# A change to a kernel

A Trainium2 kernel in raw Bass. Each change is traced through the code before it is run; then its result is given, and at the end why.

## The inputs

From the reference program:

~~~python
D_MODEL = 2048
BATCH = 1
SEQ = 256
DEPTH = 1
NSA_HEADS = 16
NSA_GROUPS = 4
NSA_HEADS_PER_GROUP = NSA_HEADS // NSA_GROUPS
NSA_HEAD_DIM = 64
NSA_ROPE_DIM = NSA_HEAD_DIM // 4
CMP_BLOCK = 32
CMP_STRIDE = 16
CMP_HIDDEN = 256
SEL_BLOCK = 64
SEL_TOPK = 16
WINDOW = 512
N_NSA_BRANCHES = 3
MLA_HEADS = 16
MLA_Q_RANK = 512
MLA_KV_RANK = 256
MLA_NOPE_DIM = 64
MLA_ROPE_DIM = 32
MLA_V_DIM = 64
PEER_HEADS = 8
PEER_N_KEYS = 128
PEER_N_EXPERTS = PEER_N_KEYS * PEER_N_KEYS
PEER_QUERY_DIM = 256
PEER_TOPK = 16
PEER_TOKEN_BLOCK = 128
N_BRANCHES = 2
ROPE_THETA = 500000.0
NORM_EPS = 1e-6
Q_BLOCK = 128
SEL_Q_BLOCK = 32
NEG_INF = -1e30
FORCE_BONUS = 1e4
IN_SIZES = (NSA_HEADS * NSA_HEAD_DIM,
            N_NSA_BRANCHES * 2 * NSA_GROUPS * NSA_HEAD_DIM,
            N_NSA_BRANCHES * NSA_HEADS,
            MLA_Q_RANK,
            MLA_KV_RANK,
            MLA_ROPE_DIM,
            N_BRANCHES * D_MODEL)
IN_COLS = sum(IN_SIZES)
~~~

The reference program's inputs, by name, type and shape:

~~~text
x: float32 [1, 256, 2048]
c: float32 [1, 2048]
positions: int32 [1, 256]
ada_w: float32 [1, 2048, 12288]
ada_b: float32 [1, 12288]
attn_pre_g: float32 [1, 2048]
attn_post_g: float32 [1, 2048]
w_in: float32 [1, 2048, 7504]
cmp_pe: float32 [1, 2, 32, 64]
cmp_w1: float32 [1, 2, 2048, 256]
cmp_b1: float32 [1, 2, 256]
cmp_w2: float32 [1, 2, 256, 64]
mla_q_norm_g: float32 [1, 512]
mla_w_q_up: float32 [1, 512, 1536]
mla_kv_norm_g: float32 [1, 256]
mla_w_kv_up: float32 [1, 256, 2048]
w_branch_nsa: float32 [1, 1024, 2048]
w_branch_mla: float32 [1, 1024, 2048]
w_out: float32 [1, 2048, 2048]
ffn_pre_g: float32 [1, 2048]
ffn_post_g: float32 [1, 2048]
peer_w_q: float32 [1, 2048, 2048]
peer_sub_keys: float32 [1, 8, 2, 128, 128]
peer_u: float32 [1, 16384, 2048]
peer_v: float32 [1, 16384, 2048]
~~~

## The kernel

This version passes the check below. Parts that the changes do not touch are left out, as marked.

~~~python
from contextlib import ExitStack
import numpy as np
import concourse.bass as bass
from concourse import mybir
ALU = mybir.AluOpType
ACT = mybir.ActivationFunctionType
AX_X = mybir.AxisListType.X
F32 = mybir.dt.float32
F32R = mybir.dt.float32r
I32 = mybir.dt.int32
U32 = mybir.dt.uint32
P = 128
D = 2048
SEQ = 256
NT = SEQ // P
KD = D // P
NC = 512
HEADS, GROUPS, HD = 16, 4, 64
# ... lines 19 to 32 left out
EPS = 1e-6
# ... lines 34 to 36 left out
PH, NK, TOPK = 8, 128, 16
RING = 8
BATCH = 4
# ... lines 40 to 46 left out
class Chain:
    def __init__(self, eng, sem):
        self.eng, self.sem, self.n, self.i, self.step = eng, sem, 0, None, 0
    def did(self, ins):
        ins.then_inc(self.sem, 1)
        self.n += 1
        return ins
    def wait(self):
        self.eng.wait_ge(self.sem, self.n if self.i is None else self.i * self.step + self.n)
    def link(self, ins):
        self.did(ins)
        self.wait()
# ... lines 59 to 63 left out
def build(nc, x, c, positions, ada_w, ada_b, attn_pre_g, attn_post_g, w_in, cmp_pe, cmp_w1, cmp_b1, cmp_w2,
          mla_q_norm_g, mla_w_q_up, mla_kv_norm_g, mla_w_kv_up, w_branch_nsa, w_branch_mla, w_out,
          ffn_pre_g, ffn_post_g, peer_w_q, peer_sub_keys, peer_u, peer_v, out):
    mod_dram = nc.dram_tensor("mod_rows", [4, D], F32).ap()
# ... lines 68 to 77 left out
    with ExitStack() as ctx:
        def sem(name):
            return ctx.enter_context(nc.semaphore(name))
        KW = 256
        AR, WR, PR, GR, ER, FR, ACCR, IR, SR, TR = 16, 32, 27, 32, 32, 32, 8, 8, 6, 4
        total = AR + WR + PR + GR + ER + FR + ACCR + IR + SR + TR
        arena_at = -(-nc.sbuf_base // 32) * 32
        arena = ctx.enter_context(nc.sbuf_tensor("arena", [P, total * KW], F32))
        o_a = 0
        o_w = o_a + AR * KW
        o_p = o_w + WR * KW
        o_g = o_p + PR * KW
        o_e = o_g + GR * KW
        o_f = o_e + ER * KW
        o_c = o_f + FR * KW
        o_i = o_c + ACCR * KW
        o_s = o_i + IR * KW
        o_t = o_s + SR * KW
        def at(off, *dims):
            n = int(np.prod(dims))
            v = arena[:, off:off + n]
            names = ["a", "b", "c", "d", "e"][:len(dims)]
            if len(dims) > 1:
                v = v.rearrange("p (" + " ".join(names) + ") -> p " + " ".join(names), **dict(zip(names, dims)))
            return v
# ... lines 103 to 125 left out
        cmpH = at(o_g + 10 * KW, 2, 2, GROUPS * NCMP)
        qg_row = at(o_g + 11 * KW, MQ)
        kvg_row = at(o_g + 13 * KW, MKV)
        csc = at(o_g + 14 * KW, NT * HEADS, NCMP)
        Pc = at(o_g + 18 * KW, NT, HEADS, 32)
        w2k = at(o_g + 22 * KW, 2, 2, HD)
        w2v = at(o_g + 23 * KW, 2, HD)
        lat_junk = at(o_g + 24 * KW, MQ)
        vc = at(o_g + 30 * KW, GROUPS, HD)
        krst = at(o_g + 31 * KW, NT, MD)
        qT = at(o_e + 16 * KW, PAIRS, SEQ)
        kT = at(o_e + 24 * KW, 2, GROUPS, SEQ)
        qm = at(o_e + 16 * KW, NT, HEADS * MD)
        kvm = at(o_p, NT, HEADS * 2 * MN)
        s_prob = at(o_s, 2, 384)
        probT = at(o_s + 3 * KW, 2, 384)
        PcT = at(o_t, GROUPS, SEQ)
        mT = at(o_t, 2, 4, P)
        oT_hi, oT_lo = split_at("oT_hi", o_f, 16, SEQ), split_at("oT_lo", o_f + 16 * KW, 16, SEQ)
        SPLIT = 4
        w_raw = split_at("w_raw", o_w, SPLIT, 2, NC, dt=F32)
        w_lo = split_at("w_lo", o_w, SPLIT, 2, NC)
        w_hi = split_at("w_hi", o_w + 16 * KW, SPLIT, 2, NC)
# ... lines 149 to 164 stand in the diff
        sst = at(o_t, 2, NK)
        stmp = at(o_t + KW, 2 * NK)
        cand = at(o_t, TOPK, TOPK)
        onehot = at(o_t + 2 * KW, 2, TOPK, TOPK)
        diag = [at(o_s + P * i, P) for i in range(8)]
        sq_junk = at(o_p + 24 * KW, NC)
        slot_off = ([o_w + 8 * KW * i for i in range(4)] + [o_p + 8 * KW * i for i in range(3)] + [o_c]
                    + [o_e + 8 * KW * i for i in range(4)]
                    + [o_f + 8 * KW * i for i in range(3)] + [o_i])
        Urow = [at(o, D) for o in slot_off[:RING]]
        Vrow = [at(o, D) for o in slot_off[RING:2 * RING]]
        def sb(name, shape, dt=F32):
            return ctx.enter_context(nc.sbuf_tensor(name, shape, dt))
        ident = sb("ident", [P, P])
# ... lines 179 to 190 left out
        msq = sb("msq", [P, 16])
        rstd = sb("rstd", [P, 16])
# ... lines 193 to 201 left out
        eps = sb("eps", [P, 1])
        ysq = sb("ysq", [P, NT, D // NC])
# ... lines 204 to 222 left out
        PS = ctx.enter_context(nc.psum_tensor("PS", [P, 8, 512], F32))
        dve_done, pool_done = sem("dve_done"), sem("pool_done")
        dve_passed, pool_passed = sem("dve_passed"), sem("pool_passed")
        x_in, x2_in, small_in, rows_in, consts = sem("x_in"), sem("x2_in"), sem("small_in"), sem("rows_in"), sem("consts")
# ... lines 227 to 229 left out
        mod_ready, mod_stored = sem("mod_ready"), sem("mod_stored")
# ... lines 231 to 234 left out
        msq_ready, root_ready = sem("msq_ready"), sem("root_ready")
# ... lines 236 to 254 left out
        krst_ready, kr_in, kr_out, qm_roped, mt_in, mt_out = (
            sem("krst_ready"), sem("kr_in"), sem("kr_out"), sem("qm_roped"), sem("mt_in"), sem("mt_out"))
        row_in, rows_f_in, last_row_in = sem("row_in"), sem("rows_f_in"), sem("last_row_in")
        ones_gain, modrow_in = sem("ones_gain"), sem("modrow_in")
# ... lines 259 to 267 stand in the diff
        u_in = [sem(f"u_in{i}") for i in range(RING)]
# ... lines 269 to 275 stand in the diff
        CH_FIRST, QTRS = 2, D // NC
        CH_QUP, CH_KVUP, CH_GATE = HEADS * MD // NC, HEADS * 2 * MN // NC, 8
        TAIL0 = len(MAIN) * NC
        TAIL = GM0 - TAIL0
# ... lines 280 to 284 left out
        AHEAD = 3
        W_OUT = W_BR + 4 * 8
        W_PQ = W_OUT + 4 * 8
# ... lines 288 to 290 left out
        TR_AT, TR_LAST, SK_AT = 4, 6, 4
# ... lines 292 to 294 left out
        RMS_X, RMS_LAT, RMS_Y, RMS_X1, RMS_F = 0, 2, 6, 8, 10
# ... lines 296 to 309 left out
        def _(sp):
            for t in range(NT):
                sp.dma_start(X0[:, t, :], x_v[:, t, :]).then_inc(x_in, 16)
            def load(m, src, cols=NC):
                if m >= WSLOTS:
                    sp.wait_ge(w_used, m - WSLOTS + 1)
                sp.dma_start(wring[:, m % WSLOTS, :, 0:cols], src).then_inc(w_landed[m % WSLOTS], 16)
# ... lines 317 to 319 left out
            for m in range(CH_FIRST * 8):
                q, c_, h = m // 4, m // 2 % 2, m % 2
                if m % 4 == 0 and q < 2:
                    sp.wait_ge(ada_used, 2 + 7 * q)
# ... lines 324 to 326 left out
            for k in range(8):
                m = W_CMP + k
                sp.wait_ge(w_used, m - WSLOTS + 1)
# ... lines 330 to 343 left out
            def load_split(m, src):
                sp.wait_ge(w_used, m - SPLIT + 1)
                sp.dma_start(w_raw[:, m % SPLIT, :, :], src).then_inc(split_in[m % SPLIT], 16)
            sp.wait_ge(w_used, W_BR)
            for n in range(4):
# ... lines 349 to 352 left out
                if n == 0:
                    sp.wait_ge(ada_cols, 2 * QTRS + 4)
                    sp.wait_ge(mod_stored, 16)
                    sp.dma_start(gate_a_row, mod_dram[0, :].partition_broadcast(P)).then_inc(row_in, 16)
            for n in range(4):
                for k in range(8):
                    load_split(W_OUT + 8 * n + k, wo_v[:, 2 * k:2 * k + 2, n * NC:(n + 1) * NC])
# ... lines 360 to 373 stand in the diff
                sp.dma_start(out_v[:, t, :], X[:, t, :]).then_inc(out_stored, 16)
            sp.wait_ge(out_stored, 16 * NT)
        @block.gpsimd
        def _(pool):
            ch = Chain(pool, pool_done)
            def ada_first(n):
# ... lines 380 to 382 left out
                pool.dma_start(ada_ring[:, n % ADA_SLOTS, :].rearrange("p (j n) -> p j n", j=4),
                               ada_v[:, 4 * j:4 * j + 4, seg * D + q * NC:seg * D + (q + 1) * NC]).then_inc(
                    ada_in[n % ADA_SLOTS], 16)
            def ada_row(r):
                seg, j = 2 + r // KD, r % KD
                pool.wait_ge(ada_used, ROW0 - 3 + r if r < KD + 2 else ROW0 - 1 + r)
                pool.dma_start(ada_ring[:, ada_slot(r)[0], :], ada_v[:, j, seg * D:(seg + 1) * D]).then_inc(
# ... lines 390 to 392 left out
            pool.memset(ident[:, :], 0.0).then_inc(pool_done, 1)
# ... lines 394 to 398 left out
            ch.wait()
# ... lines 400 to 411 left out
            def twice(dst, src, ready):
                for copy in range(2):
                    pool.tensor_copy(dst[:, :, copy, :], src.rearrange("p (g d) -> p g d", g=GROUPS)).then_inc(ready, 1)
# ... lines 415 to 422 left out
            pool.wait_ge(rope_ready, 3)
            for b in range(2):
                k0 = KV0 + (b + 1) * 2 * GROUPS * HD
                for t in range(NT):
# ... lines 427 to 435 stand in the diff
                pool.tensor_copy(idx_now[:, now, :], idx_next[:, :]).then_inc(idx_taken, 1)
                pool.wait_ge(idx_taken, u + 2)
                pool.sem_inc(pool_passed, 1)
                for b in range(TOPK // BATCH):
                    for tab, ring, free, landed in ((u_tab, Urow, u_free, u_in), (v_tab, Vrow, v_free, v_in)):
                        pool.wait_ge(free, u * TOPK + (b + 1) * BATCH)
                        pool.sem_inc(pool_passed, 1)
                        for e in range(b * BATCH, (b + 1) * BATCH):
                            pool.indirect_dma_start(
# ... lines 445 to 451 stand in the diff
        @block.scalar
        def _(act):
            with nc.allow_non_contiguous_dma("a few hundred words"):
                act.dma_start(ccol[:, :], c.rearrange("o (p j) -> (o p) j", p=P)).then_inc(c_in, 16)
            act.dma_start(shift_row, ada_b[0, 0:D].partition_broadcast(P)).then_inc(first_rows_in, 16)
            act.dma_start(scale_row, ada_b[0, D:2 * D].partition_broadcast(P)).then_inc(first_rows_in, 16)
# ... lines 458 to 464 left out
            def root(n, col, cnt):
                act.wait_ge(msq_ready, n)
                nc.scalar.activation(rstd[:, col:col + cnt], msq[:, col:col + cnt], ACT.Sqrt).then_inc(root_ready, 1)
            def bank_out(n, dst):
                act.wait_ge(tr_done, n + 1)
                nc.scalar.copy(dst, PS[:, 4 + n % 4, :].rearrange("p (a b) -> p a b", b=P)).then_inc(tr_out[0], 1)
            root(1, RMS_X, NT)
            for n in range(0, TB_H, 2):
                bank_out(n, hT[:, 2 * n:2 * n + 4, 0:P])
            def chunk_out(n, used, dst, out_sem):
# ... lines 475 to 487 left out
            def mod_store(k):
                act.wait_ge(mod_ready, k + 1)
                act.dma_start(mod_dram[k, :].rearrange("(k n) -> k n", k=4), mod_sb[k:P:32, :]).then_inc(mod_stored, 16)
# ... lines 491 to 497 left out
            for copy in range(2):
                act.dma_start(w2k[:, :, copy, :], w2_v[:, 0, :, :]).then_inc(rows_in, 16)
            act.dma_start(w2v, w2_v[:, 1, :, :]).then_inc(rows_in, 16)
            act.wait_ge(ones_gain, 2)
            for k in range(4):
                act.dma_start(mod_bias[k:P:32, :],
                              ada_b[0, (2 + k) * D:(3 + k) * D].rearrange("(k n) -> k n", k=4)).then_inc(modrow_in, 16)
# ... lines 505 to 510 left out
            nc.scalar.copy(cmp_cols[:, :], PS[:, 4, 0:36]).then_inc(cmpcols_ready, 1)
            main_out(2, W_C2 + 8)
            for b in range(4):
                act.wait_ge(kt2_in, b + 1)
                nc.scalar.copy(KT2[HD:P, b // 2, 2 * (b % 2):2 * (b % 2) + 2, 0:SEQ - 1],
                               PS[HD:P, 4 + b, :].rearrange("p (g t) -> p g t", g=2)[:, :, 1:SEQ]).then_inc(kt2_ready, 1)
            main_out(3, W_C3 + 8)
            for s in range(2):
                act.wait_ge(w_used, W_CMP + 4 * (s + 1))
                for h in range(2):
                    ins = nc.scalar.activation(cmpH[:, s, h, :], PS[:, 4 + 2 * s + h, 0:GROUPS * NCMP], ACT.Gelu_apprx_tanh,
                                               bias=cmp_cols[:, 32 + 2 * s + h:33 + 2 * s + h])
# ... lines 523 to 539 left out
            nc.scalar.activation(csc, csc, ACT.Exp, scale=NSA_SCALE).then_inc(cexp_ready, 1)
            chunk_out(7, gate_tile(0) + 8, lambda t: gates_v[:, t, 0:NC], pj_out)
            act.wait_ge(lat_in, 1)
            nc.scalar.copy(cqT[:, :, 0:P], PS[:, 6, :].rearrange("p (a b) -> p a b", b=P)).then_inc(lat_act, 1)
            act.wait_ge(lat_in, 3)
            nc.scalar.copy(ckvT.rearrange("p j t -> p (j t)"), PS[:, 0, :]).then_inc(lat_act, 1)
            act.wait_ge(pct_in, 1)
            nc.scalar.copy(PcT[:, 0:2, :].rearrange("p g t -> p (g t)"), PS[:, 4, :]).then_inc(pct_act, 1)
            def softmax_exp(n, scale):
                act.wait_ge(nmax_ready, n + 1)
                for t in range(NT):
                    lo, hi = (0, P) if t == 0 else (P, 3 * P)
                    ins = nc.scalar.activation(s_prob[:, n % 2, lo:hi], s_prob[:, n % 2, lo:hi], ACT.Exp,
                                               bias=nmax[:, n % 2, t:t + 1], scale=scale,
                                               accum_out=ssum[:, n % 2, t:t + 1])
                ins.then_inc(exp_done, 1)
            def probs_out(n):
# ... lines 557 to 559 left out
                nc.scalar.copy(probT[:, n % 2, :], PS[:, 2 + n % 2, 0:384]).then_inc(pt_out, 1)
            def pair_out(p):
                act.wait_ge(weighed, 4 * (p + 1) if p < PAIRS else NSA_UNITS + 2 * (p - PAIRS + 1))
                nc.scalar.copy(oT_hi[:, p, :], PS[:, 4, 0:SEQ]).then_inc(o_hi, 1)
# ... lines 564 to 580 left out
            for r in range(2):
                nc.scalar.copy(mT[MN:MD, r, 2:4, :].rearrange("p a b -> p (a b)"), PS[MN:MD, 5, 0:SEQ]).then_inc(kr_out, 1)
            def heads_out(n):
# ... lines 584 to 587 left out
                nc.scalar.copy(mT[0:MN, n % 2, 2:4, :].rearrange("p a b -> p (a b)"), PS[0:MN, 5, SEQ:2 * SEQ]).then_inc(
# ... lines 589 to 605 left out
            def w_high(m):
                act.wait_ge(split_in[m % SPLIT], 16 * ((m - W_BR) // SPLIT + 1))
                nc.scalar.copy(w_hi[:, m % SPLIT, :, :], w_raw[:, m % SPLIT, :, :]).then_inc(hi_ready, 1)
            def merged_high(c_):
                act.wait_ge(mtr_in, c_ + 1)
                for t in range(NT):
                    nc.scalar.copy(mergedT_hi[:, 4 * c_:4 * c_ + 4, t * P:(t + 1) * P],
                                   PS[:, 4 * (c_ % 2) + t, :].rearrange("p (a b) -> p a b", b=P)).then_inc(mtr_hi, 1)
# ... lines 614 to 625 stand in the diff
            for c_ in range(4):
                for m in range(AHEAD, AHEAD + 8):
                    w_high(W_BR + 8 * c_ + m)
                    if c_ and m == TR_AT + AHEAD - 1:
# ... lines 630 to 634 left out
            act.wait_ge(eps_ready, 1)
            nc.scalar.activation(msq[:, 15:16], eps[:, :], ACT.Sqrt)
            for n in range(4):
                for m in range(AHEAD, AHEAD + 8):
# ... lines 639 to 673 stand in the diff
            fetch(PS[:, 0, 0:2 * NK])
            for n in range(8):
                act.wait_ge(sc_in, n + 1)
                nc.scalar.copy(scores[:, n // 4, 2 * (n % 4):2 * (n % 4) + 2, :],
# ... lines 678 to 680 left out
            def gate_exp(u):
                act.wait_ge(top_ready, u + 1)
                nc.scalar.activation(gate_e[:, :], top[:, 2, :], ACT.Exp, bias=gate_s[:, 0:1],
                                     accum_out=gate_s[:, 1:2]).then_inc(gexp_ready, 1)
            def unit(u, last=False):
# ... lines 686 to 688 left out
                for b in range(TOPK // BATCH):
                    cols = slice(b * BATCH, (b + 1) * BATCH)
                    act.wait_ge(u_free, u * TOPK + (RING + (b + 1) * BATCH))
                    nc.scalar.activation(act_g[:, cols], dots[:, cols], ACT.Gelu_apprx_tanh).then_inc(gelu_ready, 1)
# ... lines 693 to 695 left out
                    act.wait_ge(coef_ready, u * 4 + (b + 1))
                    for e in range(b * BATCH, (b + 1) * BATCH):
                        nc.scalar.activation(diag[e % 8], ident[:, :], ACT.Copy,
                                             scale=coef[:, e:e + 1]).then_inc(diag_ready, 1)
# ... lines 700 to 720 stand in the diff
                pe.wait_ge(w_landed[m % WSLOTS], 16 * (m // WSLOTS + 1))
            def transposes(n, srcs):
                if n >= 4:
                    pe.wait_ge(tr_out[n % 2], n // 2 - 1)
                for k, s in enumerate(srcs):
                    r = s.shape[0]
                    ins = nc.tensor.transpose(PS[0:s.shape[1], 4 + n % 4, k * P:k * P + r], s, ident[0:r, 0:r])
# ... lines 728 to 730 left out
            def split_product(dst, a_hi, a_lo, b_hi, b_lo, start, stop):
                nc.tensor.matmul(dst, a_hi, b_hi, start=start, stop=False)
                nc.tensor.matmul(dst, a_hi, b_lo, start=False, stop=False)
                return nc.tensor.matmul(dst, a_lo, b_hi, start=False, stop=stop)
            def products(bank, m, w, k, lhs, ktiles, cols=NC):
                kk = 2 * w + k
                for t in range(NT):
                    ins = nc.tensor.matmul(PS[:, bank + t, 0:cols], lhs[:, kk, t * P:(t + 1) * P],
                                           wring[:, m % WSLOTS, k, 0:cols], start=(kk == 0), stop=(kk == ktiles - 1))
                return ins
            def chunk(bank, m, lhs, ktiles, cols=NC):
# ... lines 742 to 779 left out
            nc.tensor.transpose(PS[:, 4, 0:36], cmp_rows[:, :], ident[0:36, 0:36]).then_inc(cmprow_in, 1)
# ... lines 781 to 843 left out
            for odd in range(2):
                half = slice(HD * odd, HD * odd + HD)
# ... lines 846 to 892 left out
            def weigh(n, head, v, first, last):
                dst = PS[HD * (head % 2):HD * (head % 2) + HD, 4, :]
# ... lines 895 to 904 left out
            for n in range(NSA_UNITS + 2):
                if n % 16 == 0 and n < NSA_UNITS:
                    column_sums(n // 16)
                if n < NSA_UNITS:
                    h, b = n // 2, n % 2
                    half = slice(HD * (h % 2), HD * (h % 2) + HD)
# ... lines 911 to 991 left out
            for c_ in range(4):
# ... lines 993 to 995 left out
                for w in range(8):
# ... lines 997 to 1000 left out
                    for k in range(2):
                        for t in range(NT):
                            kk = 2 * (w % 4) + k
                            j, cols = 2 * w + k, slice(t * P, (t + 1) * P)
# ... lines 1005 to 1010 left out
            for n in range(4):
                if n >= 2:
                    pe.wait_ge(y_sq1, n - 1)
                    pe.wait_ge(y_mul0, n - 1)
                for w in range(8):
                    m = W_OUT + 8 * n + w
                    if n == 0 and w == TR_LAST:
                        turn_merged(3)
                        pe.wait_ge(mtr_lo, 2 * 4)
                    if n == 2 and w == SK_AT:
                        pe.wait_ge(sk_in, 16)
                        for b in range(4):
                            for k in range(4):
                                ins = nc.tensor.transpose(PS[:, 4 + b, k * P:(k + 1) * P], sk_raw[:, 4 * b + k, :], ident[:, :])
                            ins.then_inc(sk_tr, 1)
                    split_tile_ready(m)
                    for k in range(2):
                        for t in range(NT):
                            kk, cols = 2 * w + k, slice(t * P, (t + 1) * P)
                            ins = split_product(PS[:, 2 * (n % 2) + t, :], mergedT_hi[:, kk, cols],
                                                mergedT_lo[:, kk, cols], w_hi[:, m % SPLIT, k, :],
# ... lines 1032 to 1047 stand in the diff
                if n >= 2:
                    pe.wait_ge(q_out, n - 1)
                for w in range(8):
# ... lines 1051 to 1061 stand in the diff
                                                   start=False, stop=(kk == KD - 1))
                    ins.then_inc(w_used, 1)
            pe.wait_ge(q_out, 4)
            for n in range(8):
                t = n // 4
                for k in range(4):
                    hp = 4 * (n % 4) + k
                    ins = nc.tensor.matmul(PS[:, n, k * NK:(k + 1) * NK], qryT[:, hp, t * P:(t + 1) * P], skT[:, hp, :],
# ... lines 1070 to 1072 left out
            def unit(u, bank):
                for e in range(TOPK):
                    pe.wait_ge(v_in[e % RING], u * 32 + 16 * (e // RING + 1))
                    pe.wait_ge(diag_ready, u * TOPK + (e + 1))
                    for k in range(4):
                        ins = nc.tensor.matmul(PS[:, bank + k, :], diag[e % 8], Vrow[e % RING][:, k * NC:(k + 1) * NC],
# ... lines 1079 to 1081 left out
            for bank in range(8):
                nc.tensor.matmul(PS[:, bank, :], zeros, scores[:, 0, 0:2, :].rearrange("p h n -> p (h n)"),
# ... lines 1084 to 1088 left out
        def _(dve):
            v = nc.vector
            ch = Chain(dve, dve_done)
# ... lines 1092 to 1094 left out
            for k, (s, n) in enumerate(((u_free, RING), (v_free, RING))):
                v.memset(msq[:, k:k + 1], 0.0).then_inc(s, n)
            v.memset(rstd[:, 0:1], 0.0).then_inc(idx_taken, 1)
# ... lines 1098 to 1100 left out
            def inverse_root(n, col, cnt):
                dve.wait_ge(root_ready, n)
                link(v.reciprocal(rstd[:, col:col + cnt], rstd[:, col:col + cnt]))
            v.memset(eps[:, :], EPS).then_inc(eps_ready, 1)
# ... lines 1105 to 1108 left out
            ins.then_inc(msq_ready, 1)
            inverse_root(1, RMS_X, NT)
            dve.wait_ge(silu_ready, 1)
            def bank_out(n, dst):
                dve.wait_ge(tr_done, n + 1)
                v.tensor_copy(dst, PS[:, 4 + n % 4, :].rearrange("p (a b) -> p a b", b=P)).then_inc(tr_out[1], 1)
            for q in range(QTRS):
                cols = slice(q * NC, (q + 1) * NC)
                for n in range(8 * q, 8 * q + 8):
                    dve.wait_ge(ada_in[n % ADA_SLOTS], 16 * (n // ADA_SLOTS + 1))
                    for k in range(4):
# ... lines 1120 to 1122 left out
                        if j >= 2:
                            if k == 1:
                                dve.wait_ge(ada_used, n)
                            else:
                                dve.wait_ge(dve_done, ch.n if k == 0 else ch.n - 1)
# ... lines 1128 to 1131 left out
                        ch.did(ins) if k < 3 else ins.then_inc(ada_used, 1)
# ... lines 1133 to 1142 left out
                for t in range(NT):
# ... lines 1144 to 1146 left out
                    v.tensor_tensor(h_tok[:, t, cols], h_tok[:, t, cols], shift_row[:, cols], ALU.add).then_inc(htok_ready, 1)
# ... lines 1148 to 1191 left out
            def rope(c0, heads, done):
                for t in range(NT):
# ... lines 1194 to 1197 left out
                    link(ins) if t == 0 else ins.then_inc(done, 1)
# ... lines 1199 to 1261 left out
            dve.sem_inc(msq_ready, 1)
# ... lines 1263 to 1292 left out
            v.tensor_tensor(Pc[:, :, :, 0:NCMP], csc4, cm01, ALU.mult).then_inc(cprob_ready, 1)
# ... lines 1294 to 1297 left out
            def mask_max(n, scale):
# ... lines 1299 to 1308 left out
                v.tensor_scalar(nmax[:, r, :], smax[:, r, :], -scale, None, ALU.mult).then_inc(nmax_ready, 1)
            def normalise(n, gate=None):
# ... lines 1311 to 1316 left out
                v.tensor_scalar(s_prob[:, r, P:3 * P], s_prob[:, r, P:3 * P], srec[:, r, 1:2], None, ALU.mult).then_inc(
                    prob_ready, 1)
            def pair_low(p):
                dve.wait_ge(o_hi, p + 1)
                v.tensor_tensor(oT_lo[:, p, :], PS[:, 4, 0:SEQ], oT_hi[:, p, :].bitcast(F32), ALU.subtract).then_inc(o_lo, 1)
            def mod_out(k):
                dve.wait_ge(modrow_in, 16 * 7)
                dve.wait_ge(ada_cols, 2 * QTRS + k + 1)
                if k:
                    dve.wait_ge(mod_stored, 16 * k)
                link(v.tensor_tensor(mod_sb, PS[:, 5, :], mod_bias[:, :], ALU.add))
                v.scalar_tensor_tensor(out=mod_sb, in0=mod_sb, scalar=1.0 if k == 2 else 0.0, in1=mod_gain[:, :],
                                       op0=ALU.add, op1=ALU.mult).then_inc(mod_ready, 1)
# ... lines 1330 to 1356 left out
            def w_low(m):
                dve.wait_ge(hi_ready, m - W_BR + 1)
                v.tensor_tensor(w_lo[:, m % SPLIT, :, :], w_raw[:, m % SPLIT, :, :],
                                w_hi[:, m % SPLIT, :, :].bitcast(F32), ALU.subtract).then_inc(lo_ready, 1)
            def merged_low(c_):
                for t in range(NT):
                    dve.wait_ge(mtr_hi, 2 * c_ + t + 1)
                    cols = slice(t * P, (t + 1) * P)
                    v.tensor_tensor(mergedT_lo[:, 4 * c_:4 * c_ + 4, cols],
                                    PS[:, 4 * (c_ % 2) + t, :].rearrange("p (a b) -> p a b", b=P),
                                    mergedT_hi[:, 4 * c_:4 * c_ + 4, cols].bitcast(F32), ALU.subtract).then_inc(mtr_lo, 1)
            for m in range(AHEAD):
                w_low(W_BR + m)
            for c_ in range(4):
# ... lines 1371 to 1378 left out
                cols = slice(c_ * NC, (c_ + 1) * NC)
                for t in range(NT):
                    for b in range(2):
                        ins = v.tensor_tensor(mtmp[:, t, b, :], PS[:, 4 * (c_ % 2) + 2 * t + b, :], gates[:, t, b, cols],
                                              ALU.mult)
                ins.then_inc(br_out, 1)
                dve.wait_ge(br_out, c_ + 1)
                for t in range(NT):
                    ins = v.tensor_tensor(merged[:, t, cols], mtmp[:, t, 0, :], mtmp[:, t, 1, :], ALU.add)
                ins.then_inc(merged_ready, 1)
            for n in range(4):
                for m in range(AHEAD, AHEAD + 8):
                    w_low(W_OUT + 8 * n + m)
                    if n == 0 and m == TR_LAST:
                        merged_low(3)
                dve.wait_ge(row_in, 16)
                dve.wait_ge(w_used, W_OUT + 8 * (n + 1))
                cols = slice(n * NC, (n + 1) * NC)
                for t, done, theirs in ((1, y_mul1, None), (0, y_mul0, y_sq0)):
# ... lines 1398 to 1439 stand in the diff
            link(v.tensor_copy(iota_f[:, :], iota_i[:, :]))
            def settled():
                ch.wait()
                dve.sem_inc(dve_passed, 1)
            def top16(row, values, work):
                ch.did(v.max(top[:, row, 0:8], values))
                settled()
                v.max_index(topi[:, row, 0:8], top[:, row, 0:8], values)
                ch.did(v.match_replace(work, top[:, row, 0:8], values, -3e38))
                settled()
                ch.did(v.max(top[:, row, 8:16], work))
                settled()
                ch.did(v.max_index(topi[:, row, 8:16], top[:, row, 8:16], work))
                settled()
            def topk_parts(u):
                def halves(s):
# ... lines 1456 to 1459 left out
                    top16(s, sst[:, s, :], stmp[:, 0:NK])
                def candidates():
                    link(v.tensor_tensor(cand, top[:, 0, :].unsqueeze(2).to_broadcast([P, TOPK, TOPK]),
# ... lines 1463 to 1465 left out
                    v.tensor_scalar(gate_s[:, 0:1], top[:, 2, 0:1], -1.0, None, ALU.mult).then_inc(top_ready, 1)
                def experts():
# ... lines 1468 to 1477 left out
                    v.scalar_tensor_tensor(out=idx_next[:, :], in0=i12[:, 0, :], scalar=float(NK), in1=i12[:, 1, :],
                                           op0=ALU.mult, op1=ALU.add).then_inc(idx_ready, 1)
# ... lines 1480 to 1484 left out
            def unit(u, t, last=False):
                link(v.tensor_copy(gate_now[:, :], gate_next[:, :]))
                parts = [] if last else topk_parts(u + 1)
                def coefs(b):
                    cols = slice(b * BATCH, (b + 1) * BATCH)
                    dve.wait_ge(gelu_ready, u * 4 + (b + 1))
                    v.tensor_tensor(coef[:, cols], act_g[:, cols], gate_now[:, cols], ALU.mult).then_inc(coef_ready, 1)
                for b in range(TOPK // BATCH):
                    for e in range(b * BATCH, (b + 1) * BATCH):
                        dve.wait_ge(u_in[e % RING], u * 32 + 16 * (e // RING + 1))
                        row = Urow[e % RING]
                        v.tensor_tensor_reduce(row, row, h2[:, t, :], 1.0, 0.0, ALU.mult, ALU.add,
# ... lines 1497 to 1500 left out
                dve.wait_ge(coef_ready, u * 4 + 4)
            def finish(t):
                dve.wait_ge(y_ready, t + 1)
                dve.wait_ge(last_row_in, 16)
# ... lines 1505 to 1511 stand in the diff
                v.tensor_tensor(X[:, t, :], X[:, t, :], ys, ALU.add).then_inc(out_ready, 1)
            for part in topk_parts(0):
                part()
            with dve.Fori(0, PH) as u:
                ch.enter(u, TOPK_STEPS + 1)
                unit(u, 0)
                ch.leave(PH)
            finish(0)
            with dve.Fori(0, PH - 1) as u:
                ch.enter(u, TOPK_STEPS + 1)
                unit(u + PH, 1)
                ch.leave(PH - 1)
            unit(2 * PH - 1, 1, last=True)
# ... lines 1525 to 1543 left out
~~~

## The check

Each version is built for the chip and then run in the instruction-level simulator with its race detector on. The run must end, and the outputs must be finite and agree with the reference within bounds. A version can fail by a data race, a semaphore race, a deadlock, NaN or inf, wrong values, a read of memory that it has not written, or a refusal by the build. The simulator fills memory that was never written with NaN and refuses most reads of bytes that still belong to an earlier tile. The race detector takes semaphore waits and drains, with what follows from them, as order. Queue order serves between TensorE's matmuls and transposes, except in the row-tile case below; on another engine it does not order a compute instruction's write after an earlier compute instruction's read, whatever the distance. It also counts as data races, when nothing orders them, two engines on one PSUM bank and 32-partition quadrant, reads included; two matmuls from different row tiles of one tiling mode into one bank and quadrant; and two Pool instructions in which different Q7 cores both read or both write the same 16 partitions, the cores being counted from each operand's start partition. A wait on an engine's compute instruction covers its earlier compute instructions. Most reads of SBUF or PSUM bytes last written under another tensor's name are refused, padding included.

## Change 1, to the kernel above

~~~diff
--- before.py
+++ after.py
@@ -149,16 +149,22 @@
         merged = at(o_p, NT, D)
         mtmp = at(o_p + 16 * KW, 2, 2, NC)
         mergedT_hi, mergedT_lo = split_at("mergedT_hi", o_a, KD, SEQ), split_at("mergedT_lo", o_e, KD, SEQ)
-        y = at(o_e + 16 * KW, NT, D)
+        y = at(o_p + 8 * KW, NT, D)
+        ys = at(o_f + 16 * KW, NT, D)
+        cross_junk = at(o_t, NT, NC)
+        diag_r = at(o_s + 4 * KW, NT, P)
+        sums, stat = at(o_p + 26 * KW, 3, NT, D // NC), at(o_p + 26 * KW + 32, 8, NT)
+        shift_k = at(o_p + 24 * KW, 4, P)
         gate_a_row = at(o_c, D)
         shift_f_row = at(o_f, D)
         scale_f_row = at(o_f + 8 * KW, D)
         sq_y = at(o_s, NT, NC)
+        x_junk = at(o_i, D)
         X = at(o_g, NT, D)
         h2 = at(o_g + 16 * KW, NT, D)
         h2T = split_at("h2T", o_e, KD, 2, SEQ)
-        sk_raw = at(o_p + 16 * KW, 2 * PH, P)
-        skT = at(o_p + 8 * KW, 2 * PH, NK)
+        sk_raw = at(o_g + 24 * KW, 2 * PH, P)
+        skT = at(o_p, 2 * PH, NK)
         qryT = at(o_f, 2 * PH, SEQ)
         scores = at(o_a, NT, PH, 2 * NK)
         gate_f_row = at(o_f + 24 * KW, D)
@@ -259,9 +265,10 @@
         br_out, merged_ready = sem("br_out"), sem("merged_ready")
         mtr_in, mtr_hi, mtr_lo = sem("mtr_in"), sem("mtr_hi"), sem("mtr_lo")
         y_sq0, y_sq1, y_mul0, y_mul1 = sem("y_sq0"), sem("y_sq1"), sem("y_mul0"), sem("y_mul1")
+        y_gsq, x_sq, shift_in, diag_made = sem("y_gsq"), sem("x_sq"), sem("shift_in"), sem("diag_made")
         sk_in, sk_tr, sk_out = sem("sk_in"), sem("sk_tr"), sem("sk_out")
-        h2a_ready, h2_half, h2tr_in, h2_hi, h2_lo = (sem("h2a_ready"), sem("h2_half"), sem("h2tr_in"), sem("h2_hi"),
-                                                     sem("h2_lo"))
+        h2b_ready, h2tr_in, h2_hi, h2_lo, h2_ready = (sem("h2b_ready"), sem("h2tr_in"), sem("h2_hi"), sem("h2_lo"),
+                                                      sem("h2_ready"))
         q_half, q_out, sc_in, sc_out = sem("q_half"), sem("q_out"), sem("sc_in"), sem("sc_out")
         sst_ready, top_ready, gexp_ready, idx_ready, idx_taken = (sem("sst_ready"), sem("top_ready"), sem("gexp_ready"),
                                                                   sem("idx_ready"), sem("idx_taken"))
@@ -269,7 +276,7 @@
         v_in = [sem(f"v_in{i}") for i in range(RING)]
         u_free, v_free = sem("u_free"), sem("v_free")
         gelu_ready, coef_ready, diag_ready, y_ready = sem("gelu_ready"), sem("coef_ready"), sem("diag_ready"), sem("y_ready")
-        eps_ready, x1_ready, sq_done = sem("eps_ready"), sem("x1_ready"), sem("sq_done")
+        eps_ready, sq_done = sem("eps_ready"), sem("sq_done")
         zeros_ready = sem("zeros_ready")
         out_ready, out_stored = sem("out_ready"), sem("out_stored")
         MAIN = (2, 3, 4, 0, 1, 5)
@@ -360,14 +367,16 @@
                 if n == 0:
                     sp.wait_ge(merged_ready, 4)
                     sp.dma_start(sk_raw, peer_sub_keys.rearrange("l h s n d -> n (l h s) d")).then_inc(sk_in, 16)
-                if n == 1:
+                if n == 0:
                     sp.wait_ge(mod_stored, 16 * 4)
-                    for dst, row in ((shift_f_row, 1), (scale_f_row, 2)):
+                    for dst, row in ((scale_f_row, 2), (shift_f_row, 1)):
                         sp.dma_start(dst, mod_dram[row, :].partition_broadcast(P)).then_inc(rows_f_in, 16)
+                    sp.dma_start(shift_k[0:4, :, :], mod_dram[1, :].rearrange("(a b d) -> b a d", a=4, b=4)).then_inc(shift_in, 16)
             for n in range(4):
                 for k in range(8):
                     load_split(W_PQ + 8 * n + k, wpq_v[:, 2 * k:2 * k + 2, n * NC:(n + 1) * NC])
-                if n == 1:
+                if n == 2:
+                    sp.wait_ge(h2b_ready, 8)
                     sp.dma_start(gate_f_row, mod_dram[3, :].partition_broadcast(P)).then_inc(last_row_in, 16)
             for t in range(NT):
                 sp.wait_ge(out_ready, t + 1)
@@ -427,9 +436,6 @@
                     twice(k2dup[:, b, t, :, :, :], proj[:, t, k0:k0 + GROUPS * HD], k2dup_ready)
             for r in range(8, 4 * KD):
                 ada_row(r)
-            pool.wait_ge(rows_f_in, 32)
-            pool.wait_ge(x1_ready, 1)
-            pool.tensor_tensor(h2[:, 0, :], X[:, 0, :], scale_f_row, ALU.mult).then_inc(h2a_ready, 1)
             def unit(u, now):
                 pool.wait_ge(idx_ready, u + 1)
                 pool.sem_inc(pool_passed, 1)
@@ -445,7 +451,7 @@
                                 ring[e % RING], None, tab,
                                 bass.IndirectOffsetOnAxis(ap=idx_now[:, now, e:e + 1], axis=0)).then_inc(landed[e % RING], 16)
             pool.wait_ge(sc_out, 8)
-            pool.wait_ge(h2_lo, 8)
+            pool.wait_ge(h2_ready, NT)
             with pool.Fori(0, PH) as i:
                 for k in range(2):
                     unit(i * 2 + k, k)
@@ -614,12 +620,17 @@
             def y_squares(n):
                 act.wait_ge(w_used, W_OUT + 8 * (n + 1))
                 if n:
-                    act.wait_ge(y_sq1, n)
+                    act.wait_ge(y_gsq, 2 * n)
                 nc.scalar.activation(sq_y[:, 0, :], PS[:, 2 * (n % 2), :], ACT.Square, scale=float(D) ** -0.5,
-                                     accum_out=ysq[:, 0, n:n + 1]).then_inc(y_sq0, 1)
+                                     accum_out=sums[:, 0, 0, n:n + 1]).then_inc(y_sq0, 1)
                 act.wait_ge(y_mul1, n + 1)
                 nc.scalar.activation(sq_y[:, 1, :], PS[:, 2 * (n % 2) + 1, :], ACT.Square, scale=float(D) ** -0.5,
-                                     accum_out=ysq[:, 1, n:n + 1]).then_inc(y_sq1, 1)
+                                     accum_out=sums[:, 0, 1, n:n + 1]).then_inc(y_sq1, 1)
+                for t, made, done in ((1, y_mul1, y_sq1), (0, y_mul0, y_sq0)):
+                    act.wait_ge(made, n + 1)
+                    act.wait_ge(done, n + 1)
+                    nc.scalar.activation(sq_y[:, t, :], y[:, t, n * NC:(n + 1) * NC], ACT.Square, scale=float(D) ** -0.5,
+                                         accum_out=sums[:, 1, t, n:n + 1]).then_inc(y_gsq, 1)
             for m in range(AHEAD):
                 w_high(W_BR + m)
             act.wait_ge(gate_out, 7)
@@ -639,35 +650,47 @@
                     w_high(W_OUT + 8 * n + m)
                     if n == 0 and m == TR_LAST:
                         merged_high(3)
-                    if n == 1 and m == AHEAD:
+                    if n == 0 and m == TR_LAST + 1:
                         act.wait_ge(merged_ready, 4)
                         for t in range(NT):
                             act.dma_start(X[:, t, :], x_v[:, t, :]).then_inc(x2_in, 16)
+                    if n == 1 and m in (5, 8):
+                        t = m // 8
+                        act.wait_ge(mod_stored, 16 * 4)
+                        if t:
+                            act.wait_ge(x_sq, 1)
+                        act.wait_ge(x2_in, 16 * NT)
+                        nc.scalar.activation(x_junk, X[:, t, :], ACT.Square, scale=float(D) ** -0.5,
+                                             accum_out=stat[:, 0, t:t + 1]).then_inc(x_sq, 1)
                     if n == 2 and m == SK_AT + AHEAD - 1:
                         for k in range(4):
                             act.wait_ge(sk_tr, k + 1)
                             nc.scalar.copy(skT[:, 4 * k:4 * k + 4, :],
                                            PS[:, 4 + k, :].rearrange("p (a b) -> p a b", b=P)).then_inc(sk_out, 1)
                 y_squares(n)
-            root(3, RMS_Y, NT)
-            for t in range(NT):
-                act.wait_ge(x1_ready, t + 1)
-                nc.scalar.activation(at(o_a + 8 * t * KW, D), X[:, t, :], ACT.Square, scale=float(D) ** -0.5,
-                                     accum_out=msq[:, RMS_X1 + t:RMS_X1 + t + 1]).then_inc(sq_done, 1)
-                act.wait_ge(sq_done, t + 1)
-                nc.scalar.activation(rstd[:, RMS_X1 + t:RMS_X1 + t + 1], msq[:, RMS_X1 + t:RMS_X1 + t + 1], ACT.Sqrt,
-                                     bias=eps[:, :]).then_inc(root_ready, 1)
-            for n in range(8):
-                t, a = n // 4, 4 * (n % 4)
+            for k in range(2):
+                act.wait_ge(msq_ready, 3 + k)
+                nc.scalar.activation(stat[:, 6 + k, :], stat[:, 4 + k, :], ACT.Sqrt).then_inc(root_ready, 1)
+            def h2_high(n):
+                a, t = 4 * (n // 2), n % 2
                 act.wait_ge(h2tr_in, n + 1)
                 nc.scalar.copy(h2T[:, a:a + 4, 0, t * P:(t + 1) * P],
-                               PS[:, (n + 4) % 8, :].rearrange("p (a b) -> p a b", b=P)).then_inc(h2_hi, 1)
+                               PS[:, 4 + n % 4, :].rearrange("p (a b) -> p a b", b=P)).then_inc(h2_hi, 1)
             for n in range(4):
-                for m in range(AHEAD, min(AHEAD + 8, 32 - 8 * n)):
+                h2_high(n)
+            w_high(W_PQ + AHEAD)
+            for n in range(4, 6):
+                h2_high(n)
+            w_high(W_PQ + AHEAD + 1)
+            w_high(W_PQ + AHEAD + 2)
+            for n in range(6, 8):
+                h2_high(n)
+            for n in range(4):
+                for m in range(AHEAD + (3 if n == 0 else 0), min(AHEAD + 8, 32 - 8 * n)):
                     w_high(W_PQ + 8 * n + m)
                 act.wait_ge(w_used, W_PQ + 8 * (n + 1))
                 for k in range(4):
-                    nc.scalar.copy(qryT[:, 4 * n + k, :], PS[:, 4 * ((n + 1) % 2) + k, 0:SEQ]).then_inc(q_half, 1)
+                    nc.scalar.copy(qryT[:, 4 * n + k, :], PS[:, 4 * (n % 2) + k, 0:SEQ]).then_inc(q_half, 1)
             def fetch(src):
                 nc.scalar.copy(sst.rearrange("p s n -> p (s n)"), src).then_inc(sst_ready, 1)
             act.wait_ge(sc_in, 1)
@@ -700,21 +723,22 @@
             def e_squares(t):
                 act.wait_ge(v_free, RING + (t + 1) * PH * TOPK)
                 for k in range(D // NC):
-                    act.wait_ge(sq_done, NT + 4 * t + k)
+                    if 4 * t + k:
+                        act.wait_ge(sq_done, 4 * t + k)
                     nc.scalar.activation(sq_junk, PS[:, 4 * t + k, :], ACT.Square, scale=float(D) ** -0.5,
                                          accum_out=ysq[:, t, k:k + 1]).then_inc(sq_done, 1)
-                act.wait_ge(sq_done, NT + 4 * t + 4)
+                act.wait_ge(sq_done, 4 * t + 4)
                 act.sem_inc(y_ready, 1)
             gate_exp(0)
             with act.Fori(0, PH) as u:
                 unit(u)
             e_squares(0)
-            root(4, RMS_F, 1)
+            root(5, RMS_F, 1)
             with act.Fori(0, PH - 1) as u:
                 unit(u + PH)
             unit(2 * PH - 1, True)
             e_squares(1)
-            root(5, RMS_F + 1, 1)
+            root(6, RMS_F + 1, 1)
         @block.tensor
         def _(pe):
             def tile_ready(m):
@@ -1032,16 +1056,25 @@
                                                 w_lo[:, m % SPLIT, k, :], start=(kk == 0), stop=(kk == KD - 1))
                     ins.then_inc(w_used, 1)
             pe.wait_ge(sk_out, 4)
-            for n in range(8):
-                t, a = n // 4, 4 * (n % 4)
-                pe.wait_ge(h2_half, 2 * t + (n % 4) // 2 + 1)
-                if n == 4:
-                    pe.wait_ge(y_sq1, 4)
-                    pe.wait_ge(y_mul0, 4)
+            pe.wait_ge(shift_in, 16)
+            def shift_first(n):
+                nc.tensor.matmul(PS[:, 4 + n % 4, :].rearrange("p (a b) -> p a b", b=P), shift_k[0:4, n // 2, :],
+                                 ident[0:4, 0:4].unsqueeze(2).to_broadcast([4, 4, P]),
+                                 start=True, stop=False)
+            def turn_h2(n):
+                a, t = 4 * (n // 2), n % 2
+                pe.wait_ge(h2b_ready, n + 1)
                 for k in range(4):
-                    ins = nc.tensor.transpose(PS[:, (n + 4) % 8, k * P:(k + 1) * P], h2[:, t, (a + k) * P:(a + k + 1) * P],
-                                              ident[:, :])
+                    ins = nc.tensor.matmul(PS[:, 4 + n % 4, k * P:(k + 1) * P], h2[:, t, (a + k) * P:(a + k + 1) * P],
+                                           diag_r[:, t, :], start=False, stop=(k == 3))
                 ins.then_inc(h2tr_in, 1)
+            for n in range(4):
+                shift_first(n)
+            pe.wait_ge(diag_made, NT)
+            for n in range(4):
+                turn_h2(n)
+            pe.wait_ge(y_sq1, 4)
+            pe.wait_ge(y_mul0, 4)
             for n in range(4):
                 if n == 1:
                     pe.wait_ge(h2_lo, 8)
@@ -1051,11 +1084,16 @@
                     m = W_PQ + 8 * n + w
                     split_tile_ready(m)
                     if n == 0 and w % 2 == 0:
-                        pe.wait_ge(h2_lo, 4 + w // 2 + 1)
+                        if w in (2, 4):
+                            for k in range(2):
+                                pe.wait_ge(h2_lo, w - 1 + k)
+                                shift_first(w + 2 + k)
+                                turn_h2(w + 2 + k)
+                        pe.wait_ge(h2_lo, w + 2)
                     for k in range(2):
                         for blk in range(4):
                             kk, cols = 2 * w + k, slice(blk * P, (blk + 1) * P)
-                            bank = 4 * ((n + 1) % 2) + blk
+                            bank = 4 * (n % 2) + blk
                             nc.tensor.matmul(PS[:, bank, :].rearrange("p (s t) -> p s t", s=2), w_hi[:, m % SPLIT, k, cols],
                                              h2T[:, kk, :, :], start=(kk == 0), stop=False)
                             ins = nc.tensor.matmul(PS[:, bank, 0:SEQ], w_lo[:, m % SPLIT, k, cols], h2T[:, kk, 0, :],
@@ -1398,42 +1436,77 @@
                     if theirs is not None:
                         dve.wait_ge(theirs, n + 1)
                     v.tensor_tensor(y[:, t, cols], PS[:, 2 * (n % 2) + t, :], gate_a_row[:, cols], ALU.mult).then_inc(done, 1)
+                dve.wait_ge(x2_in, 16 * NT)
+                dve.wait_ge(rows_f_in, 32)
+                if n == 2:
+                    dve.wait_ge(sk_tr, 4)
+                if n == 1 or n == 2:
+                    v.tensor_tensor(h2[:, n - 1, :], X[:, n - 1, :], scale_f_row, ALU.mult)
+                for t, made in ((1, y_mul1), (0, y_mul0)):
+                    dve.wait_ge(made, n + 1)
+                    if n:
+                        dve.wait_ge(dve_done, ch.n - 3)
+                    ch.did(v.tensor_tensor_reduce(cross_junk[:, t, :], X[:, t, cols], y[:, t, cols], 1.0 / D, 0.0, ALU.mult,
+                                                  ALU.add, sums[:, 2, t, n:n + 1]))
+                    ch.did(v.tensor_tensor(ys[:, t, cols], y[:, t, cols], scale_f_row[:, cols], ALU.mult))
             dve.wait_ge(y_sq1, 4)
-            dve.wait_ge(y_sq0, 4)
-            link(v.tensor_reduce(msq[:, RMS_Y:RMS_Y + NT], ysq[:, :, :], AX_X, ALU.add))
-            v.tensor_scalar(msq[:, RMS_Y:RMS_Y + NT], msq[:, RMS_Y:RMS_Y + NT], EPS, None, ALU.add).then_inc(msq_ready, 1)
-            dve.wait_ge(y_mul1, 4)
-            dve.wait_ge(y_mul0, 4)
-            dve.wait_ge(x2_in, 16 * NT)
-            inverse_root(3, RMS_Y, NT)
-            for t in range(NT):
-                v.scalar_tensor_tensor(out=X[:, t, :], in0=y[:, t, :], scalar=rstd[:, RMS_Y + t:RMS_Y + t + 1],
-                                       in1=X[:, t, :], op0=ALU.mult, op1=ALU.add).then_inc(x1_ready, 1)
-            dve.wait_ge(x1_ready, NT)
-            dve.wait_ge(rows_f_in, 32)
-            v.tensor_tensor(h2[:, 1, :], X[:, 1, :], scale_f_row, ALU.mult).then_inc(h2a_ready, 1)
-            for t in range(NT):
-                inverse_root(4 + t, RMS_X1 + t, 1)
-                if t == 0:
-                    dve.wait_ge(h2a_ready, 2)
-                for half in range(2):
-                    cols = slice(half * D // 2, (half + 1) * D // 2)
-                    v.scalar_tensor_tensor(out=h2[:, t, cols], in0=h2[:, t, cols],
-                                           scalar=rstd[:, RMS_X1 + t:RMS_X1 + t + 1], in1=shift_f_row[:, cols],
-                                           op0=ALU.mult, op1=ALU.add).then_inc(h2_half, 1)
-            for n in range(8):
-                t, a = n // 4, 4 * (n % 4)
+            dve.wait_ge(y_gsq, 8)
+            dve.wait_ge(x_sq, NT)
+            ch.wait()
+            link(v.tensor_reduce(stat[:, 1:4, :], sums[:, :, :, :], AX_X, ALU.add))
+            v.tensor_scalar(stat[:, 4, :], stat[:, 1, :], EPS, None, ALU.add).then_inc(msq_ready, 1)
+            ch.did(v.tensor_scalar(stat[:, 0, :], stat[:, 0, :], EPS, None, ALU.add))
+            dve.wait_ge(root_ready, 3)
+            link(v.reciprocal(stat[:, 6, :], stat[:, 6, :]))
+            link(v.tensor_tensor(stat[:, 2, :], stat[:, 2, :], stat[:, 6, :], ALU.mult))
+            link(v.scalar_tensor_tensor(out=stat[:, 2, :], in0=stat[:, 3, :], scalar=2.0, in1=stat[:, 2, :],
+                                        op0=ALU.mult, op1=ALU.add))
+            link(v.tensor_tensor(stat[:, 2, :], stat[:, 2, :], stat[:, 6, :], ALU.mult))
+            v.tensor_tensor(stat[:, 5, :], stat[:, 2, :], stat[:, 0, :], ALU.add).then_inc(msq_ready, 1)
+            def h2_part(n):
+                t, cols = n % 2, slice(n // 2 * NC, (n // 2 + 1) * NC)
+                v.scalar_tensor_tensor(out=h2[:, t, cols], in0=ys[:, t, cols], scalar=stat[:, 6, t:t + 1],
+                                       in1=h2[:, t, cols], op0=ALU.mult, op1=ALU.add).then_inc(h2b_ready, 1)
+            def h2_low(n):
+                a, t = 4 * (n // 2), n % 2
                 dve.wait_ge(h2_hi, n + 1)
                 v.tensor_tensor(h2T[:, a:a + 4, 1, t * P:(t + 1) * P],
-                                PS[:, (n + 4) % 8, :].rearrange("p (a b) -> p a b", b=P),
+                                PS[:, 4 + n % 4, :].rearrange("p (a b) -> p a b", b=P),
                                 h2T[:, a:a + 4, 0, t * P:(t + 1) * P].bitcast(F32), ALU.subtract).then_inc(h2_lo, 1)
+            h2_part(0)
+            dve.wait_ge(root_ready, 4)
+            link(v.reciprocal(stat[:, 7, :], stat[:, 7, :]))
+            for t in range(NT):
+                v.tensor_scalar(diag_r[:, t, :], ident[:, :], stat[:, 7, t:t + 1], None, ALU.mult).then_inc(diag_made, 1)
+            for n in range(1, 4):
+                h2_part(n)
+            h2_low(0)
+            h2_low(1)
+            for n in range(4, 8):
+                h2_part(n)
+            h2_low(2)
+            h2_low(3)
+            w_low(W_PQ + AHEAD)
+            h2_low(4)
+            h2_low(5)
+            w_low(W_PQ + AHEAD + 1)
+            w_low(W_PQ + AHEAD + 2)
+            h2_low(6)
+            h2_low(7)
             for n in range(4):
-                for m in range(AHEAD, min(AHEAD + 8, 32 - 8 * n)):
+                for m in range(AHEAD + (3 if n == 0 else 0), min(AHEAD + 8, 32 - 8 * n)):
                     w_low(W_PQ + 8 * n + m)
+                    if n == 1 and m in (4, 8):
+                        t = m // 8
+                        dve.wait_ge(h2tr_in, 8)
+                        v.scalar_tensor_tensor(out=X[:, t, :], in0=y[:, t, :], scalar=stat[:, 6, t:t + 1],
+                                               in1=X[:, t, :], op0=ALU.mult, op1=ALU.add)
+                        v.scalar_tensor_tensor(out=h2[:, t, :], in0=h2[:, t, :], scalar=stat[:, 7, t:t + 1],
+                                               in1=shift_f_row, op0=ALU.mult, op1=ALU.add).then_inc(h2_ready, 1)
                 for k in range(4):
                     dve.wait_ge(q_half, 4 * n + k + 1)
                     ins = v.tensor_tensor(qryT[:, 4 * n + k, :], qryT[:, 4 * n + k, :],
-                                          PS[:, 4 * ((n + 1) % 2) + k, SEQ:2 * SEQ], ALU.add)
+                                          PS[:, 4 * (n % 2) + k, SEQ:2 * SEQ], ALU.add)
                 ins.then_inc(q_out, 1)
             v.memset(zeros, 0.0).then_inc(zeros_ready, 1)
             dve.wait_ge(consts, 7)
@@ -1505,7 +1578,7 @@
                 link(v.tensor_reduce(msq[:, RMS_F + t:RMS_F + t + 1], ysq[:, t, :], AX_X, ALU.add))
                 v.tensor_scalar(msq[:, RMS_F + t:RMS_F + t + 1], msq[:, RMS_F + t:RMS_F + t + 1], EPS, None,
                                 ALU.add).then_inc(msq_ready, 1)
-                inverse_root(6 + t, RMS_F + t, 1)
+                inverse_root(5 + t, RMS_F + t, 1)
                 ys = PS[:, 4 * t:4 * t + 4, :].rearrange("p a b -> p (a b)")
                 link(v.scalar_tensor_tensor(out=ys, in0=ys, scalar=rstd[:, RMS_F + t:RMS_F + t + 1], in1=gate_f_row,
                                             op0=ALU.mult, op1=ALU.mult))
~~~

### Trace

1. The hunks in diff order.
 - Arena: `y` moves to `o_p + 8 * KW`. `ys`, `cross_junk`, `diag_r`, `sums`, `stat`, `shift_k` and `x_junk` are new. `sk_raw` moves to `o_g + 24 * KW` and `skT` to `o_p`. `qryT`, `shift_f_row` and `scale_f_row` keep their places.
 - Semaphores: `y_gsq`, `x_sq`, `shift_in`, `diag_made`, `h2b_ready`, `h2_ready` are added; `h2a_ready`, `h2_half`, `x1_ready` go.
 - SP: the f rows load at n == 0, `shift_k` is added, and `gate_f_row` waits on `h2b_ready` 8.
 - Pool: the h2 product goes, and the gather waits on `h2_ready`.
 - ACT: squares go into `sums`, x squares into `stat`, there are two roots, `h2_high` is interleaved, and query banks become `4 * (n % 2)`. `sq_done` and root numbers are renumbered.
 - PE: `shift_first` and `turn_h2` replace the transposes, in banks 4 to 7.
 - DVE: cross sums, `ys`, the `stat` algebra, `h2_part`, `h2_low`, and a late X and h2 update in the query loop at n == 1.
 - `finish` uses `inverse_root(5 + t, ...)`.

2. Arena sizes, in KW of 256 floats. `y` has 4096 floats, o_p 8..24. `shift_k` is 24..26, and `sums` (24 floats) plus `stat` (16 floats at +32) lie in 26..27, inside PR = 27. `cross_junk` is 4 in o_t, `diag_r` is at o_s 4..5, `x_junk` is 8 in o_i. All fit. `y` covers half of `merged` and all of `mtmp`. Its first write waits `w_used, W_OUT + 8 * (n + 1)`, after `turn_merged(3)` on PE, so this closes.

3. `sk_raw` now lies over `h2[:, 1, :]` (o_g 24..32). Does the early h2 write destroy it? DVE writes `h2[:, n - 1, :]` for tile 1 at n == 2 after `dve.wait_ge(sk_tr, 4)`, which PE gives after all sixteen transposes. Closed. `skT` at o_p 0..8 is written at n == 2, when `merged` is dead.

4. The algebra. `sums` rows are raw squares, gated squares and the cross term, reduced to stat 1, 2, 3. Row 6 becomes r = 1/sqrt(stat1 + EPS). Row 2 becomes (2*cross + g*r)*r; row 5 adds mean x squared plus EPS. That is the mean square of x + r*y. `h2_part` makes `ys`*r + X*scale, and `diag_r` multiplies by row 7. For `shift_first`, `shift_k[b, a, d]` is shift at 512a + 128b + d, and the broadcast identity selects b, so the bank receives the correct shift. `start=True` precedes and `turn_h2` accumulates with `start=False`. The values entering `h2T` are right.

5. The cross chain. Each n adds four to `ch.n`: cross 1, ys 1, cross 0, ys 0. At n = 1, with c = 4 past the base, the wait on `ch.n - 3` is for base + 1, the earlier cross 1; two instructions later it is base + 3, the earlier cross 0. Both junk reuses are ordered.

6. Bank recycling. Parts 4 and 5 wait at w = 2 for `h2_lo` 1 and 2; parts 6 and 7 wait at w = 4 for 3 and 4. Those are the subtractions from the same banks 4..7. Each subtraction waits `h2_hi`, so ACT's read is covered too. The products at n = 0 use banks 0..3, released by `y_sq1` 4, `y_mul0` 4. At n = 1 banks 4..7 wait `h2_lo` 8. Closed.

7. Does the interleaving deadlock? PE at w = 2 needs tile W_PQ+2, prepared in the output loop. ACT makes tile 3 after `h2_high(3)`, then waits for part 4, which PE gives at w = 2. Tile 4 follows `h2_high(5)`; PE turns 6 and 7 at w = 4 with tile 4 ready. DVE issues `w_low` for tile 3 before `h2_low(4)`, and tiles 4 and 5 before `h2_low(6)`. The cycle does not close.

8. Counts. The inline loop uses 3 and 4 through `msq_ready`, then `root` 5 and 6; the DVE waits are `root_ready` 3, 4, then 5 + t. `e_squares` starts without the NT offset and skips the wait at zero. Consistent.

9. The late update. It reads `in1=shift_f_row` at n == 1, m == 4 and m == 8. Who else writes those bytes? `shift_f_row = at(o_f, D)` is floats 0..2047 of o_f. `qryT = at(o_f, 2 * PH, SEQ)` is floats 0..4095, 256 per row. ACT's copies at n = 0 write rows 0..3, floats 0..1023; at n = 1 rows 4..7, floats 1024..2047. In the old code the shift row was used before any query copy; now it is read after.

10. Order of the n = 0 copies. DVE leaves its n = 0 pass through `dve.wait_ge(q_half, 4 * n + k + 1)`, so the copies and DVE's own additions come before the m == 4 read. That is ordered, but `h2[:, 0, 0:1024]` then receives queries in place of shift. `h2` goes into the expert dots through `h2[:, t, :]`, so the values are wrong on every schedule.

11. Order of the n = 1 copies against the t = 1 read. ACT waits `w_used, W_PQ + 16`. PE reaches that after tile W_PQ+15, which DVE prepares at n = 1, m = 7. DVE then does `w_low` at m = 8 (tile 16) and only afterwards the X and h2 instructions for t = 1. PE's tile 15 does not need tile 16, so `w_used` W_PQ+16 follows m = 7 but says nothing about the read after m = 8.

12. Could ACT's own path supply the order? Before its copies it runs `w_high` up to tile 18. The load of tile 18 waits `w_used` W_PQ+15, and `w_high` waits only `split_in`. Neither asks for DVE's low half of tile 16 or for `h2_ready`. Conversely, DVE's read waits only `h2tr_in` 8, not `q_half` of n = 1. So ACT's write of floats 1024..2047 and DVE's read of `shift_f_row` for t = 1 are unordered both ways. The t = 0 read at m == 4 does precede the low half of tile 7 more (m = 7) and is covered.

13. Remaining places. `gate_f_row` (o_f 24..32) covers `ys[:, 1, :]`, and its load waits `h2b_ready` 8, after the last reader. The scale row's last reads precede `h2b_ready`, before the queries. The dead tenants of o_i and o_t sit in omitted lines.

14. Ranking. The overlap of `qryT` and `shift_f_row` gives certain wrong values and also an unordered write and read for t = 1. The detector needs no unlucky timing for the missing order and meets it during the run, before outputs are compared. The forecast is a data race, with wrong values the alternative if the detector missed it.

Verdict before the run: it fails with a data race (chance of passing: 4 in 100).

### Result

The version failed with a data race.

~~~text
RaceCondition: Single-core race (core 0)
READ(arena) without proper synchronization with prior op WRITE(arena) which is DVE instruction #989, but this READ is only synchronized with DVE instructions through #986.
Prior Instruction I-7379 : DVE TensorTensor wait:S[q_half]>=1 out=[dt.float32@arena_set+35584:[[50432, 128], [1, 256]]] in=[dt.float32@arena_set+35584:[[50432, 128], [1, 256]], dt.float32@PS_set+256:[[4096, 128], [1, 256]]] op=AluOpType.add 
Current Instruction I-7392 : DVE TensorScalarPtr out=[dt.float32@arena_set+23296:[[50432, 128], [1, 2048]]] in=[dt.float32@arena_set+23296:[[50432, 128], [1, 2048]], dt.float32@arena_set+18990:[[50432, 128], [1, 1]], dt.float32@arena_set+35584:[[50432, 128], [1, 2048]]] op0=AluOpType.mult reverse0=False op1=AluOpType.add reverse1=False apply_transpose=False is_tensor_scalar_addr=False is_scalar_tensor_tensor=True is_tensor_tensor_scan=False negate_second_output=False  update:S[h2_ready]++1
~~~

## Trying a fix

Step 9 found this overlap. DVE I-7392, the t = 0 update of `h2`, reads 2048 floats at 35584, `shift_f_row`; I-7379, #989, wrote `qryT` row 0 there, beyond the covered #986. A wait alone would leave queries there. The row needs bytes outside `qryT`: `o_c`, once `gate_a_row` is dead.

~~~diff
--- before.py
+++ after.py
@@ -157,5 +157,5 @@
         shift_k = at(o_p + 24 * KW, 4, P)
         gate_a_row = at(o_c, D)
-        shift_f_row = at(o_f, D)
+        shift_f_row = at(o_c, D)
         scale_f_row = at(o_f + 8 * KW, D)
         sq_y = at(o_s, NT, NC)
@@ -370,10 +370,12 @@
                 if n == 0:
                     sp.wait_ge(mod_stored, 16 * 4)
-                    for dst, row in ((scale_f_row, 2), (shift_f_row, 1)):
-                        sp.dma_start(dst, mod_dram[row, :].partition_broadcast(P)).then_inc(rows_f_in, 16)
+                    sp.dma_start(scale_f_row, mod_dram[2, :].partition_broadcast(P)).then_inc(rows_f_in, 16)
                     sp.dma_start(shift_k[0:4, :, :], mod_dram[1, :].rearrange("(a b d) -> b a d", a=4, b=4)).then_inc(shift_in, 16)
             for n in range(4):
                 for k in range(8):
                     load_split(W_PQ + 8 * n + k, wpq_v[:, 2 * k:2 * k + 2, n * NC:(n + 1) * NC])
+                if n == 0:
+                    sp.wait_ge(h2b_ready, 8)
+                    sp.dma_start(shift_f_row, mod_dram[1, :].partition_broadcast(P)).then_inc(rows_f_in, 16)
                 if n == 2:
                     sp.wait_ge(h2b_ready, 8)
@@ -1438,5 +1440,5 @@
                     v.tensor_tensor(y[:, t, cols], PS[:, 2 * (n % 2) + t, :], gate_a_row[:, cols], ALU.mult).then_inc(done, 1)
                 dve.wait_ge(x2_in, 16 * NT)
-                dve.wait_ge(rows_f_in, 32)
+                dve.wait_ge(rows_f_in, 16)
                 if n == 2:
                     dve.wait_ge(sk_tr, 4)
@@ -1500,4 +1502,5 @@
                         t = m // 8
                         dve.wait_ge(h2tr_in, 8)
+                        dve.wait_ge(rows_f_in, 32)
                         v.scalar_tensor_tensor(out=X[:, t, :], in0=y[:, t, :], scalar=stat[:, 6, t:t + 1],
                                                in1=X[:, t, :], op0=ALU.mult, op1=ALU.add)
~~~

`h2b_ready` 8 follows the last read of `gate_a_row` and every wait for `rows_f_in` 16, so the second load races with neither. SP issues it before the n == 1 tiles, and all eight parts precede the low half of tile 3, so no cycle arises. `h2_ready` holds the gathers off `o_c` until both reads are over. The remaining risk is a left-out tenant of `o_c`, or a fault in the expert phase, which the failed run never reached. Chance of passing: 84 in 100.

The patched version passed the check.

The pass confirms that `shift_f_row` at `o_c`, loaded once `h2b_ready` is 8, meets neither the query writes nor the gathers; the patched version was not run on a chip. The patch cures the fault and keeps the late update. It gives up only the early load of the broadcast shift row, which now follows the first eight query tiles. No run tested the move and the split of `rows_f_in` apart.

## Why change 1 failed

Two buffers may share bytes only while every read of the first comes before the writes of the second that would destroy the value read. Before the change the last shift reads fed `h2_half`, on which the transposes and so every query copy depended, and DVE had waited for the row with `rows_f_in` 32. A second rule makes the message one between two DVE instructions: queue order does not cover a read after a write there. The Trainium skill's VectorE page agrees: the DRAIN emitted after every DVE op does not make a same-engine read-after-write safe. Only the last of the n = 0 additions increments `q_out`, and no printed DVE wait uses it before the read.

A chip would be harmed whatever the timing: DVE's `q_half` waits show that ACT has already overwritten floats 0 to 1023 of the shift row.

The trace in hindsight. Step 9 decided it by finding the overlap. The root cause is right, but the ordering fault the trace relied on is another pair: ACT's n = 1 copies against the t = 1 read. That pair is unordered in the printed code; the failing run stopped before it and does not show it.

Step 10 is false: "so the copies and DVE's own additions come before the m == 4 read. That is ordered". The `q_half` waits order ACT's copies only. The four additions precede the read in queue order alone, and the message refuses the first of them. Its conclusion that queries replace shift in `h2[:, 0, 0:1024]` stands, though the failing run stopped before it could show it. The patched version has neither the wrong values nor the t = 1 pair. Step 2 checks sizes only for `o_i` and `o_t`. Step 13 says that their earlier tenants sit in omitted lines, which is not so for `o_t`: `PcT = at(o_t, GROUPS, SEQ)` and `mT = at(o_t, 2, 4, P)` are printed, though not all of their uses are.

To carry over. When a change moves the last read of a row later, list every buffer laid over its bytes and each write to them. Where a compute instruction makes the new read, each such write that follows the row's load must be ordered after it by semaphore waits or a drain, even where reader and writer are both on VectorE. If a write has to come before the read, move the row or load it again, since a wait alone would leave the wrong bytes there.
